# A change to a kernel

A Trainium2 kernel in Tile. Each change is traced through the code before it is run; then its result is given, and at the end why.

## The inputs

From the reference program:

~~~python
D_MODEL = 1024
BATCH = 1
SEQ = 1024
DEPTH = 1
CHUNK = 64
EPS = 1e-6
CONV_CH = D_MODEL
CONV_WIDTH = 31
SGU_CH = D_MODEL
SGU_GROUPS = 8
SGU_GROUP_CH = SGU_CH // SGU_GROUPS
SGU_BLOCK = 128
IN_WIDTH = 2 * CONV_CH + 2 * SGU_CH + 2 * D_MODEL
PEER_HEADS = 8
PEER_N_KEYS = 128
PEER_N_EXPERTS = PEER_N_KEYS * PEER_N_KEYS
PEER_TOPK = 16
PEER_D_KEY = 256
PEER_D_HALF = PEER_D_KEY // 2
PEER_TOKEN_BLOCK = 128
kernel_name = "hybrid_conv_sgu_peer_adaln_block"
_drawn_inputs = setup_inputs
def setup_inputs(seed: int = 0) -> dict:
    key = jax.random.key(seed)
    ks = jax.random.split(key, 24)
    f32 = jnp.float32
    L, D = DEPTH, D_MODEL
    def nrm(k, shape, scale):
        return jax.random.normal(k, shape, f32) * scale
    return {
        "x": nrm(ks[0], (BATCH, SEQ, D), 1.0),
        "c": nrm(ks[1], (BATCH, D), 1.0),
        "w_ada": nrm(ks[2], (L, D, 6 * D), 0.5 * D ** -0.5),
        "b_ada": nrm(ks[3], (L, 6 * D), 0.01),
        "g_norm1": 1.0 + nrm(ks[4], (L, D), 0.02),
        "w_in": nrm(ks[5], (L, D, IN_WIDTH), D ** -0.5),
        "conv_dw_w": nrm(ks[6], (L, CONV_WIDTH, CONV_CH), CONV_WIDTH ** -0.5),
        "conv_dw_b": nrm(ks[7], (L, CONV_CH), 0.01),
        "conv_ln_g": 1.0 + nrm(ks[8], (L, CONV_CH), 0.02),
        "conv_ln_b": nrm(ks[9], (L, CONV_CH), 0.01),
        "w_conv_out": nrm(ks[10], (L, CONV_CH, D), CONV_CH ** -0.5),
        "sgu_ln_g": 1.0 + nrm(ks[11], (L, SGU_CH), 0.02),
        "sgu_ln_b": nrm(ks[12], (L, SGU_CH), 0.01),
        "w_spatial": nrm(ks[13], (L, SGU_GROUPS, SGU_BLOCK, SGU_BLOCK), SGU_BLOCK ** -0.5),
        "b_spatial": 1.0 + nrm(ks[14], (L, SGU_GROUPS, SGU_BLOCK), 0.02),
        "w_sgu_out": nrm(ks[15], (L, SGU_CH, D), SGU_CH ** -0.5),
        "w_out": nrm(ks[16], (L, D, D), D ** -0.5),
        "g_norm2": 1.0 + nrm(ks[17], (L, D), 0.02),
        "w_query": nrm(ks[18], (L, D, PEER_HEADS * PEER_D_KEY), D ** -0.5),
        "sub_keys": nrm(ks[19], (L, PEER_HEADS, 2, PEER_N_KEYS, PEER_D_HALF), PEER_D_HALF ** -0.5),
        "expert_u": nrm(ks[20], (L, PEER_N_EXPERTS, D), D ** -0.5),
        "expert_v": nrm(ks[21], (L, PEER_N_EXPERTS, D), 1.0),
        "g_final": 1.0 + nrm(ks[22], (D,), 0.02),
    }
def setup_inputs(seed=0):
    import zlib
    import numpy as np
    out = dict(_drawn_inputs(seed))
    spreads = {}
    factors = {'g_norm1': 3.98,
     'conv_dw_b': 64.0,
     'conv_ln_g': 200.0,
     'conv_ln_b': 200.0,
     'sgu_ln_g': 99.017,
     'sgu_ln_b': 200.0,
     'b_spatial': 85.835,
     'g_final': 22.046,
     'g_norm2': 46.895}
    for name, (base, spread) in spreads.items():
        noise = np.random.default_rng([zlib.crc32(name.encode()), seed]).standard_normal(out[name].shape)
        drawn = base * np.exp(spread * noise) if base else spread * noise
        out[name] = jnp.asarray(drawn.astype(out[name].dtype))
    for name, factor in factors.items():
        out[name] = (out[name] * factor).astype(out[name].dtype)
    return out
~~~

## The kernel

This version passes the check below. Parts that the changes do not touch are left out, as marked.

~~~python
from contextlib import ExitStack
import concourse.bass as bass
import concourse.tile as tile
from concourse import mybir
from concourse.masks import make_identity
F32 = mybir.dt.float32
F32R = mybir.dt.float32r
BF16 = mybir.dt.bfloat16
I32 = mybir.dt.int32
U32 = mybir.dt.uint32
AF = mybir.ActivationFunctionType
OP = mybir.AluOpType
AX = mybir.AxisListType
P = 128
D = 1024
J = D // P
T = 1024
EPS = 1e-6
CW = 31
H = 8
K = 16
NEG = -3.0e38
NDT = 5
NA = T // P - NDT
NB = NDT * P
PIECE = NB // 2
BLOCKS = [(0,3),(3,2),(5,3)]
TC = 32
NCH = NB // TC
NST = 6
NRAW = 2
NSO = 2
NPG = 3
SACT = 0.7
NTK = 4
GI = 4
PATTERN = "rpprp" * 2
PRE = 4
RG = 160
RP = 1
NK = 6
NGB = 6
NZ = 4
LEAD = 1.0
DLEAD = 0.3
WSLACK = 7.0
ASLACK = 3.0
DSLACK = 1.0
DLAG = 1.0
def size(ap):
    n = 1
    for s in ap.shape[1:]:
        n *= s
    return n
class Plan:
    LAT = {"pe": 0.62, "dve": 0.15, "act": 0.16, "pool": 0.08, "dma": 0.9}
    def __init__(self, nc):
        self.nc = nc
        self.t = {"pe": 0.0, "dve": 0.0, "act": 0.0, "pool": 0.0, "dma": 0.0, "sp": 0.0}
        self.regs, self.rings = {}, {}
        self.bg, self.tasks, self.epoch = [], [], 0
        self.table = 0
        self.lead = LEAD
        self.late = False
    @property
    def now(self):
        return self.t["pe"]
    def _rec(self, ap):
# ... lines 69 to 83 left out
    def _span(ap):
        dims = list(ap.ap)
        if ap.tensor.shape[0] == P and dims[0][0] >= 1 and len(dims) > 1:
            dims = dims[1:]
            lo = ap.offset % max(1, ap.ap[0][0])
        else:
            lo = ap.offset
        return lo, lo + sum((c - 1) * s for s, c in dims) + 1
    def ready(self, ap, eng=None, write=False):
        base, w, r = self._rec(ap)
        lo, hi = self._span(ap)
        t = base
        for d in ((w, r) if write else (w,)):
            for (a, b, e), x in d.items():
                if x > t and a < hi and lo < b and not (e == eng and (write or e == "pe")):
                    t = x
        return t
    def op(self, eng, cost, outs, ins):
        t = self.t[eng]
        who = "dma" if eng == "sp" else eng
        for ap in ins:
            t = max(t, self.ready(ap, eng))
        for ap in outs:
            t = max(t, self.ready(ap, who, True))
        self.t[eng] = end = t + cost
        if eng == "sp":
            self.t["dma"] = end = max(end + 0.65, self.t["dma"]) + self.xfer
            eng = "dma"
        x = end + self.LAT[eng]
        for ap in ins:
            r = self._rec(ap)[2]
            r[self._span(ap) + (eng,)] = x
        for ap in outs:
            _, w, r = self._rec(ap)
            lo, hi = self._span(ap)
            for d in (w, r):
                for k in [k for k in d if lo <= k[0] and k[1] <= hi]:
                    del d[k]
            w[(lo, hi, eng)] = x
        return x
    def mm(self, ps, w, x, start, stop):
        n = size(x)
        self.nc.tensor.matmul(ps, w, x, start=start, stop=stop)
        if w.dtype == F32:
            c = max(n / 600, 0.213)
        elif w.dtype == BF16:
            c = max(n, 64) / 2400 + 0.0025
        else:
            c = max(n, 256) / 2400 + 0.0025
        return self.op("pe", c, [ps], [w, x])
    def tr(self, ps, x, ident):
        self.nc.tensor.transpose(ps, x, ident)
        return self.op("pe", 0.11, [ps], [x])
    def _v(self, outs, ins, n, f=1.0):
        return self.op("dve", (n * f + 66) / 960, outs, ins)
    def tt(self, out, a, b, op, f=1.0):
        self.nc.vector.tensor_tensor(out=out, in0=a, in1=b, op=op)
        return self._v([out], [a, b], size(out), f)
    def ts(self, out, a, s1, s2, op0, op1=None, f=0.5):
        if op1 is None:
            self.nc.vector.tensor_scalar(out, a, s1, s2, op0=op0)
        else:
            self.nc.vector.tensor_scalar(out, a, s1, s2, op0=op0, op1=op1)
        aps = [s for s in (s1, s2) if hasattr(s, "tensor")]
        return self.op("dve", (size(out) * f + 66) / 960 + 0.061 * len(aps), [out], [a] + aps)
    def stt(self, out, a, s, b, op0, op1, accum_out=None):
        kw = {} if accum_out is None else {"accum_out": accum_out}
        self.nc.vector.scalar_tensor_tensor(out, a, s, b, op0=op0, op1=op1, **kw)
        aps = [s] if hasattr(s, "tensor") else []
        return self.op("dve", (size(out) + 66) / 960 + 0.061 * len(aps), [out] + list(kw.values()), [a, b] + aps)
    def vcopy(self, out, a):
        self.nc.vector.tensor_copy(out, a)
        return self._v([out], [a], size(out), 0.5)
    def recip(self, x):
        self.nc.vector.reciprocal(x, x)
        return self._v([x], [x], size(x) * 4)
    def reduce(self, out, x, axis=AX.X):
        self.nc.vector.tensor_reduce(out=out, in_=x, op=OP.add, axis=axis)
        return self._v([out], [x], size(x))
    def act(self, out, a, func, accum_out=None, **kw):
        aps = [kw[k] for k in ("bias", "scale") if hasattr(kw.get(k), "tensor")]
        if accum_out is not None:
            self.nc.scalar.activation(out, a, func, accum_out=accum_out, **kw)
        else:
            self.nc.scalar.activation(out, a, func, **kw)
        sets = {AF.Sqrt: 1, AF.Sigmoid: 2, AF.Silu: 3, AF.Gelu_apprx_tanh: 4, AF.Exp: 5}
        load = sets.get(func, self.table) != self.table
        self.table = sets.get(func, self.table)
        return self.op("act", (size(out) + 112) / 1200 + 0.093 * len(aps) + 1.3 * load,
                       [out] + ([] if accum_out is None else [accum_out]), [a] + aps)
    def acopy(self, out, a):
        self.nc.scalar.copy(out, a)
        return self.op("act", (size(out) + 112) / 1200, [out], [a])
    def ew(self, out, a, b, op, slack=0.0):
        n = size(out)
        r = max(self.ready(x) for x in (a, b))
        r = max(r, self.ready(out, None, True))
        v = max(self.t["dve"], r) + n / 960
        g = max(self.t["pool"], r) + n * 2.25e-3
        if g < max(v, self.now + slack):
            self.nc.gpsimd.tensor_tensor(out=out, in0=a, in1=b, op=op)
            return self.op("pool", 0.13 + n * 2.13e-3, [out], [a, b])
        return self.tt(out, a, b, op)
    def sub(self, out, a, b, slack=0.0):
        return self.ew(out, a, b, OP.subtract, slack)
    def split(self, hi, lo, x, slack=0.0):
        yield self.ready(x)
        yield self.acopy(hi, x)
        yield self.sub(lo, x, hi.bitcast(F32), slack)
    def gathered(self, out, idx):
        t = self.op("pool", 1.04, [out], [idx])
        self.t["dma"] = max(t + 0.6, self.t["dma"]) + 1.456
        w = self._rec(out)[1]
        for k in w:
            w[k] = self.t["dma"] + self.LAT["dma"]
    def store(self, out, src):
        if not self.late:
            return self.load(out, src)
        self.nc.gpsimd.dma_start(out, src)
        x = self.op("pool", 1.0, [], [src])
        self.t["dma"] = x = max(x + 0.65, self.t["dma"]) + size(src) * 4 * src.shape[0] / 360e3
        self._rec(src)[2][self._span(src) + ("dma",)] = x + self.LAT["dma"]
        self._rec(out)[1][self._span(out) + ("dma",)] = x + self.LAT["dma"]
    def load(self, out, src):
        self.nc.sync.dma_start(out, src)
        self.xfer = size(out) * 4 * out.shape[0] / 360e3
        ok = lambda x: hasattr(x.tensor, "tag_meta")
        return self.op("sp", 0.45, [out] if ok(out) else [], [src] if ok(src) else [])
    def add(self, gen, urgent=False, free=False):
        g = [gen, 0.0, False, -1 if free else 0 if urgent else 1]
        self.bg.append(g)
        return g
    def task(self, gen):
        g = [gen, 0.0, True, self.epoch]
        self.tasks.append(g)
        self.step(g)
        return g
    def step(self, g):
        if not self.alive(g) or g[0].gi_running:
            return
        r = next(g[0], "end")
        if r == "end":
            (self.tasks if g[2] else self.bg).remove(g)
        else:
            g[1] = r or 0.0
# ... lines 229 to 245 left out
    def alive(self, g):
        return g in (self.tasks if g[2] else self.bg)
    def drain(self, gs, also=()):
        while any(self.alive(g) for g in gs):
            for g in sorted((g for g in (*gs, *also) if self.alive(g)), key=lambda g: g[1]):
                self.step(g)
                for x in list(self.tasks):
                    if x[1] <= self.t["dve"] and self.alive(x):
                        self.step(x)
    def flush(self, age=0):
        self.drain([g for g in self.tasks if g[3] <= self.epoch - age and g[3] >= 0])
def build(ctx, tc, I, O):
    nc = tc.nc
    out = O["out"]
    pl = Plan(nc)
    ctx.enter_context(tc.manual_schedule())
    dram = ctx.enter_context(tc.tile_pool(name="dram", bufs=1, space=bass.MemoryType.DRAM))
    rows_d = dram.tile([4, D], F32, name="rows_d")
    h1_d = dram.tile([T, D], F32, name="h1_d")
    n2_d = dram.tile([T - NB, D], F32, name="n2_d")
    n2t_d = dram.tile([P, J, NB], F32, name="n2t_d")
    sc_d = dram.tile([T, 16 * P], F32, name="sc_d")
    g_d = dram.tile([NCH, P, P * TC], F32, name="g_d")
    e_d = dram.tile([NA, P, P], I32, name="e_d")
    ga_d = dram.tile([NA, P, P], F32, name="ga_d")
    cst = ctx.enter_context(tc.tile_pool(name="cst", bufs=1))
    ident = cst.tile([P, P], F32, name="ident")
    make_identity(nc, ident)
    eps = cst.tile([P, 1], F32, name="eps")
    nc.vector.memset(eps, EPS)
    io16 = cst.tile([P, K, K], BF16, name="io16")
    nc.gpsimd.iota(io16, pattern=[[1, K], [0, K]], base=0, channel_multiplier=0,
                   allow_small_or_imprecise_dtypes=True)
    iorep = cst.tile([P, P, NTK], BF16, name="iorep")
# ... lines 280 to 282 left out
    def route(rp, t, dst):
        vals = rp.tile([P, H, 2, K], F32, name="vals", tag="vals")
        idx = rp.tile([P, H, 2, K], U32, name="idx", tag="idx")
# ... lines 286 to 299 left out
        def fetch(q):
            while (t, q) not in stored:
                yield pl.now + 1.0
            sc = rp.tile([P, 4, P], F32, name="sc", tag="sc", bufs=2)
            pl.load(sc, sc_d[t * P:(t + 1) * P, q * 512:(q + 1) * 512].rearrange("t (a b) -> t a b", a=4))
            scs.append(sc)
# ... lines 306 to 316 left out
        idb = rp.tile([P, H, 2, K], BF16, name="idb", tag="idb")
        pl.vcopy(idb, idx)
        cand = rp.tile([P, H, 64], F32, name="cand", tag="sc", bufs=2)
        s1, s2 = vals[:, :, 0, :], vals[:, :, 1, :]
# ... lines 321 to 326 left out
        s = rp.tile([P, H, K], F32, name="s", tag="s")
        pos = rp.tile([P, H, K], U32, name="pos", tag="pos")
# ... lines 329 to 332 left out
        ta = rp.tile([P, H, K], U32, name="ta", tag="ta")
        tb = rp.tile([P, H, K], U32, name="tb", tag="tb")
        r1 = rp.tile([P, H, K], F32, name="r1", tag="r1")
        r2 = rp.tile([P, H, K], F32, name="r2", tag="r2")
# ... lines 337 to 341 left out
        t2 = rp.tile([P, H, K], F32, name="t2", tag="ta")
# ... lines 343 to 349 left out
        for p, r, o in ((0, r1, i1f), (1, r2, i2f)):
            rb = rp.tile([P, H, K], BF16, name="rb", tag="tb")
            pl.vcopy(rb, r)
            shp = [P, H // 2, K, K]
            for q in range(2):
                hs = slice(q * H // 2, (q + 1) * H // 2)
                oh = rp.tile(shp, BF16, name="oh", tag="sc", bufs=2)
# ... lines 357 to 364 left out
        m = rp.tile([P, H], F32, name="m", tag="m")
# ... lines 366 to 370 left out
        z = rp.tile([P, H], F32, name="z", tag="zs")
# ... lines 372 to 374 left out
    class Scatter:
        NQ = P // NTK
        def __init__(self, sb, psp):
            self.sb, self.psp = sb, psp
            self.routed, self.tiles, self.pgs, self.evacd = [], [], {}, 0
            self.so, self.made = [], 0
            self.gens = [pl.add(self.prepare(), free=True), pl.add(self.produce()),
                         pl.add(self.multiply(), free=True), pl.add(self.evacuate(), free=True)]
        def prepare(self):
            for t in range(NDT):
# ... lines 385 to 388 left out
                gT = self.sb.tile([P, P], F32, name="gT", tag="gT")
                iB = self.sb.tile([P, 2, P], BF16, name="iB", tag="iB")
                gB = self.sb.tile([P, 3, P], BF16, name="gB", tag="gB")
                pg = self.psp.tile([P, 512], F32, name="pg", tag="pg")
# ... lines 393 to 401 left out
        def onehots(self, n):
            gB, iB = self.tiles[0]
            q = n % self.NQ
            sl = slice(q * NTK, (q + 1) * NTK)
            o1 = self.sb.tile([P, P, NTK], BF16, name="o1", tag="o1", bufs=2)
            o2 = self.sb.tile([P, P, NTK], BF16, name="o2", tag="o2", bufs=3)
            yield max([pl.ready(x, None, True) for x in (o1, o2)] + [pl.ready(iB), pl.ready(gB)])
            for a, o in enumerate((o1, o2)):
                pl.tt(o, iorep, iB[:, a, sl].unsqueeze(1).to_broadcast([P, P, NTK]), OP.is_equal, 0.5)
            return o1, o2, gB[:, :, sl]
        def scaled(self, o1, o2, g):
            so = self.sb.tile([P, 3, P, NTK], BF16, name="so", tag="so", bufs=NSO)
            yield max(pl.ready(o1), pl.ready(so, None, True))
            shp = [P, 3, P, NTK]
            pl.tt(so, o1.unsqueeze(1).to_broadcast(shp), g.unsqueeze(2).to_broadcast(shp), OP.mult, 0.5)
            return o2, so
# ... lines 418 to 434 left out
        def multiply(self):
            for n in range(NDT * self.NQ):
                while not self.so or n - self.evacd > NPG - 1:
                    yield pl.now + 0.1
                o2, so = self.so.pop(0)
                pg = self.psp.tile([P, 512], F32, name="pg", tag="pg").rearrange("p (t i) -> p t i", t=NTK)
                yield max(pl.ready(so), pl.ready(pg, None, True))
                for v in range(NTK):
                    for a in range(3):
                        pl.mm(pg[:, v, :], o2[:, :, v], so[:, a, :, v], a == 0, a == 2)
                self.pgs[n] = pg
        def evacuate(self):
            nq = TC // NTK
            for n in range(NDT * self.NQ):
                ch, q = divmod(n, nq)
                if q == 0:
                    sts = [self.sb.tile([P, P // 4, TC], F32, name="st", tag="st", bufs=NST) for _ in range(4)]
# ... lines 452 to 464 left out
    rp = ctx.enter_context(tc.tile_pool(name="rp", bufs=1))
    fctx = ExitStack()
    ap1 = fctx.enter_context(tc.tile_pool(name="ap1", bufs=1))
    ap = fctx.enter_context(tc.tile_pool(name="ap", bufs=1))
    fc = fctx.enter_context(tc.tile_pool(name="fc", bufs=1))
    wp = fctx.enter_context(tc.tile_pool(name="wp", bufs=2))
    tp = fctx.enter_context(tc.tile_pool(name="tp", bufs=4))
    sctx = ExitStack()
    gsb = sctx.enter_context(tc.tile_pool(name="gsb", bufs=1, side="right"))
    psp = fctx.enter_context(tc.tile_pool(name="psp", bufs=8 - NPG, space=bass.MemoryType.PSUM))
    pgp = sctx.enter_context(tc.tile_pool(name="pgp", bufs=NPG, side="right", space=bass.MemoryType.PSUM))
    def psum():
        return psp.tile([P, 512], F32, name="ps", tag="ps")
    def cload(name, shape):
        t_ = fc.tile(shape, F32, name=name)
        pl.load(t_, I[name])
        return t_
    def flat(w):
        return w.rearrange("p j c -> p (j c)")
    def weights():
        def w_v():
            for cb in range(2):
                for jq in range(4):
                    yield flat(I["w_v"][cb, jq])
# ... lines 489 to 514 left out
    def fetch_w():
        src = next(wsrc, None)
        if src is not None:
            raws.append(wp.tile([P, D], F32, name="raw", tag="raw", bufs=2))
            pl.load(raws[-1], src)
    def split_w():
        if raws:
            hi = wp.tile([P, D], F32R, name="whi", tag="whi", bufs=3)
            lo = wp.tile([P, D], F32R, name="wlo", tag="wlo", bufs=3)
            raw = raws.pop(0)
            def work():
                yield from pl.split(hi, lo, raw, WSLACK)
                fetch_w()
            ahead.append((hi, lo, pl.task(work())))
            ahead[-1][2][3] = -1
    def next_w():
        hi, lo, g = ahead.pop(0)
        pl.drain([g])
        split_w()
        return hi, lo
    def mm3(ps, wh, wl, xh, xl, first, last):
        pl.mm(ps, wh, xh, first, False)
        pl.mm(ps, wh, xl, False, False)
        pl.mm(ps, wl, xh, False, last)
    ada_todo = []
    def product(xh, xl, N):
        wh, wl = next_w()
        pl.epoch += 1
        pl.flush(2)
        ps = psum()
        for j in range(J):
            js = slice(j * P, (j + 1) * P)
            mm3(ps[:, :N], wh[:, js], wl[:, js], xh[:, j, :N], xl[:, j, :N], j == 0, j == J - 1)
            pl.tick()
        return ps
    def products_t(xh, xl, nt):
        for cb in range(2):
            pv = [psum() for _ in range(nt)]
# ... lines 553 to 565 left out
    ones = fc.tile([P, P], F32, name="ones")
    nc.vector.memset(ones, 1.0)
    pl.act(cT, cT, AF.Silu)
    mcol = fc.tile([P, 4, J], F32, name="mcol")
    def ada(ch):
        which, half = divmod(ch, 2)
        acc = tp.tile([P, 512], F32, name="acc", tag="acc", bufs=3)
        row = tp.tile([P, 512], F32, name="row", tag="acc", bufs=3)
        pl.load(row, I["b_ada"][ch:ch + 1, :].partition_broadcast(P))
        hs = slice(half * 512, (half + 1) * 512)
        raw = []
        def fetch(jq):
            if jq < 4:
                raw.append(gsb.tile([P, 2, 512], F32, name="aw", tag="st", bufs=NST))
                pl.load(raw[jq], I["w_ada"][ch, jq])
# ... lines 581 to 606 left out
        if which == 4:
            pl.load(acc, I["g2"][half:half + 1, :].partition_broadcast(P))
            yield pl.ready(acc)
            yield pl.stt(acc, row, 1.0, acc, OP.add, OP.mult)
            pl.load(rows_d[2:3, hs], acc[0:1, :])
        else:
            r = {2: 0, 5: 1, 3: 3}[which]
            pl.load(rows_d[r:r + 1, hs], row[0:1, :])
    def to_T(xn, hi, lo, sl, ca, cb, spill=None):
        nf = tp.tile([P, J, P], F32, name="nf", tag="t4k", bufs=2)
        yield pl.ready(xn)
        for b in range(2):
            pt = psum()
            for a in range(4):
                j = b * 4 + a
                pl.tr(pt[:, a * P:(a + 1) * P], xn[:, j * P:(j + 1) * P], ident)
            for a in range(4):
                j = b * 4 + a
                src = pt[:, a * P:(a + 1) * P]
                if pl.t["dve"] + DLAG < pl.t["act"]:
                    pl.ts(nf[:, j, :], src, mcol[:, ca, j:j + 1], mcol[:, cb, j:j + 1], OP.mult, OP.add, 1.0)
                else:
                    pl.act(nf[:, j, :], src, AF.Identity, bias=mcol[:, cb, j:j + 1], scale=mcol[:, ca, j:j + 1])
            js = slice(b * 4, b * 4 + 4)
            f = pl.acopy(hi[:, js, sl], nf[:, js, :])
        yield f
        if spill is not None:
            pl.load(spill, nf)
        f = pl.sub(lo[:, :, sl], nf, hi[:, :, sl].bitcast(F32), 2.0)
        yield f
    def norm_tile(x, o):
        yield pl.ready(x)
        sq = tp.tile([P, D], BF16, name="sq", tag="so", bufs=2)
        ss = tp.tile([P, 1], F32, name="ss", tag="ss")
        yield pl.act(sq, x, AF.Square, accum_out=ss)
        r = tp.tile([P, 1], F32, name="rstd", tag="rstd", bufs=4)
        yield pl.act(r, ss, AF.Sqrt, bias=eps, scale=1.0 / D)
        yield pl.recip(r)
        yield pl.act(o, x, AF.Copy, scale=r)
    def mix_tables(j):
        w = tp.tile([P, P], F32, name="ws", tag="ws", bufs=2)
        pl.load(w, I["ws"][j])
        def mask():
            yield pl.ready(w)
            nc.vector.memset(w[64:128, 0:64], 0.0)
            pl._v([w], [], 64, 0.5)
        pl.task(mask())
        t_ = tp.tile([P, P], F32, name="tg", tag="tg", bufs=2)
        pl.load(t_, I["bs"][j:j + 1, :].partition_broadcast(P))
        return w, t_
    NM = max(n for _, n in BLOCKS) * P
    def big(tag, dt=F32):
        pool = ap if tag[1] in "hl" else ap1
        return pool.tile([P, J, NM], dt, name=tag, tag=tag)
    def small(name="ts"):
        return tp.tile([P, NM], F32, name=name, tag="ts", bufs=5)
    pairs = [("nh", "nl"), ("gh", "gl")]
    def pair(k):
        return [big(n, F32R) for n in pairs[k % 2]]
    def norm_in(t0, nt, k, res):
        xn = ap1.tile([P, NM // P, D], F32, name="xn", tag="act")
        xs = []
        def fetch(t):
            if t < nt:
                xs.append(tp.tile([P, D], F32, name="x", tag="t4k", bufs=2))
                pl.load(xs[t], I["x"][(t0 + t) * P:(t0 + t + 1) * P, :])
        fetch(0)
        fetch(1)
        for t in range(nt):
            yield from norm_tile(xs[t], xn[:, t, :])
            fetch(t + 2)
        while pieces:
            yield pl.now + 0.5
        res.extend(pair(k))
        for t in range(nt):
            yield from to_T(xn[:, t, :], *res, slice(t * P, (t + 1) * P), 1, 0)
    def v_of(nh, nl, nt):
        v = ap1.tile([P, NM // P, D], F32, name="v", tag="act")
# ... lines 685 to 687 left out
        def norm(t):
            st = tp.tile([P, 2, 6], F32, name="bst", tag="bst")
# ... lines 690 to 694 left out
            mv = tp.tile([P, 2], F32, name="mv", tag="mv")
            nc.vector.bn_aggr(out=mv, in_=st)
            yield pl._v([mv], [st], 12)
            r = tp.tile([P, 1], F32, name="rstd", tag="rstd", bufs=4)
# ... lines 699 to 704 left out
    def conv(zc, zs, done, N, free, res, k):
        for j in range(J):
# ... lines 707 to 710 left out
            odd = tp.tile([P, NM], F32, name="odd", tag="odd", bufs=1)
# ... lines 712 to 719 left out
            pl.ew(accs[0], accs[0], accs[1], OP.add, ASLACK)
            done.append(j)
        yield pl.ready(zc[:, J - 1, :N])
        ps = psum()
        for j in range(J):
# ... lines 725 to 742 left out
        rz = small()
        yield pl.act(rz[:, :N], pq[:, :N], AF.Sqrt, bias=eps)
        pl.recip(rz[:, :N])
        for j in range(J):
            pl.ew(zc[:, j, :N], zc[:, j, :N], rz[:, :N], OP.mult, ASLACK)
            pl.act(zc[:, j, :N], zc[:, j, :N], AF.Silu, bias=cols[:, 3, j:j + 1], scale=cols[:, 2, j:j + 1])
            yield
        while not free:
            yield pl.now + 1.0
        res.extend(pair(k))
        for j in range(J):
            yield from pl.split(res[0][:, j, :N], res[1][:, j, :N], zc[:, j, :N], ASLACK)
    class Conv:
        def __init__(self, b, nn):
            self.N, self.nn = BLOCKS[b][1] * P, nn
            self.zs, self.done, self.free, self.out = {}, [], [], []
            self.zc = big("zc")
            self.gen = pl.add(conv(self.zc, self.zs, self.done, self.N, self.free, self.out, b + 1), True)
        def glu(self, j):
            N = self.N
# ... lines 763 to 766 left out
            def rest():
                yield max(pl.ready(sg), pl.ready(pv))
                while len(self.done) < j - NZ + 1:
                    pl.step(self.gen)
                z = tp.tile([P, CW - 1 + NM], F32, name="z", tag="z", bufs=NZ)
                pl.vcopy(z[:, :CW - 1], ztail[:, j, :])
                pl.tt(z[:, CW - 1:CW - 1 + N], pv[:, :N], sg[:, :N], OP.mult)
                pl.vcopy(ztail[:, j, :], z[:, N:N + CW - 1])
                self.zs[j] = z
            pl.task(rest())
    def front(b, nn, v, cv):
        t0, nt = BLOCKS[b]
        nxt = BLOCKS[b + 1] if b + 1 < len(BLOCKS) else None
        N = nt * P
        nh, nl = nn
        tk = lambda t: slice((t0 + t) * P, (t0 + t + 1) * P)
        gh, gl = pair(b + 1)
        pend = []
        def mix(j, pu, ws, tg):
            ps = psum()
            pm, pt = ps[:, :N], ps[:, 512 - P:]
            for t in range(nt):
                pl.mm(pm[:, t * P:(t + 1) * P], v[:, t, j * P:(j + 1) * P], ws, True, True)
            pl.mm(pt, ones, ws, True, True)
            pl.task(mixed(j, pu, pm, pt, tg))
        def mixed(j, pu, pm, pt, tg):
            yield max(pl.ready(pt), pl.ready(tg))
            pl.stt(tg, pt, cols[:, 5, j:j + 1], tg, OP.mult, OP.add)
            mx = small()
            pl.stt(mx[:, :N].rearrange("p (a b) -> p a b", a=nt), pm.rearrange("p (a b) -> p a b", a=nt),
                   cols[:, 4, j:j + 1], tg.unsqueeze(1).to_broadcast([P, nt, P]), OP.mult, OP.add)
            pl.tt(mx[:, :N], mx[:, :N], pu[:, :N], OP.mult)
            yield from pl.split(gh[:, j, :N], gl[:, j, :N], mx[:, :N], ASLACK)
        if b == 0:
# ... lines 801 to 812 left out
        mg = big("act")
        def merge(m, py, sg):
            yield max(pl.ready(py), pl.ready(sg))
            pl.tt(mg[:, m, :N], py[:, :N], sg[:, :N], OP.mult)
# ... lines 817 to 832 left out
        mh, ml = pair(b)
        def merge2(m, py):
            sg = small()
            yield pl.ready(py)
            pl.tt(sg[:, :N], py[:, :N], sga[:, m, :N], OP.mult)
            pl.ew(mg[:, m, :N], mg[:, m, :N], sg[:, :N], OP.add, ASLACK)
            yield from pl.split(mh[:, m, :N], ml[:, m, :N], mg[:, m, :N], ASLACK)
# ... lines 840 to 848 left out
        h1 = ap1.tile([P, NM // P, D], F32, name="h1", tag="zc")
# ... lines 850 to 852 left out
        def gate1(cb):
            g1s.append(tp.tile([P, 512], F32, name="g1r", tag="acc", bufs=3))
            pl.load(g1s[cb], rows_d[0:1, cb * 512:(cb + 1) * 512].partition_broadcast(P))
        gate1(0)
        def residual(t, cb, po):
            hs = slice(cb * 512, (cb + 1) * 512)
            tmp = tp.tile([P, 512], F32, name="tmpo", tag="so", bufs=2)
            yield pl.ready(po)
            pl.tt(tmp, po, g1s[cb], OP.mult)
            if t + 1 == nt and cb == 0:
                gate1(1)
            pl.ew(h1[:, t, hs], h1[:, t, hs], tmp, OP.add, ASLACK)
        def n2_T(t):
            yield pl.ready(h1[:, t, :])
            pl.load(h1_d[tk(t), :], h1[:, t, :])
            yield from norm_tile(h1[:, t, :], xn[:, t, :])
            pl.drain(ada_todo[:2])
            yield from to_T(xn[:, t, :], n2h, n2l, slice(t * P, (t + 1) * P), 3, 2,
                            n2t_d[:, :, tk(t)] if t0 + t < NDT else None)
        def n2_rows(t):
            a2 = tp.tile([P, D], F32, name="a2", tag="t4k", bufs=2)
            pl.load(a2, rows_d[2:3, :].partition_broadcast(P))
            yield max(pl.ready(a2), pl.ready(xn[:, t, :]))
            f = pl.ew(a2, xn[:, t, :], a2, OP.mult, ASLACK)
            s2 = tp.tile([P, D], F32, name="s2", tag="t4k", bufs=2)
            pl.load(s2, rows_d[3:4, :].partition_broadcast(P))
            yield max(f, pl.ready(s2))
            yield pl.ew(a2, a2, s2, OP.add, ASLACK)
            r = (t0 + t - NDT) * P
            pl.load(n2_d[r:r + P, :], a2)
        def rows():
            for t in range(max(0, NDT - t0), nt):
                yield from n2_rows(t)
        for cb, po in products_t(mh, ml, nt):
            for t in range(nt):
                pl.task(residual(t, cb, po[t]))
        pl.flush()
        n2h, n2l = pair(b)
        xn = big("sga").rearrange("p j n -> p (j n)").rearrange("p (t d) -> p t d", d=D)
# ... lines 892 to 904 left out
        def scores(q4, a, qT, sk):
# ... lines 906 to 908 left out
            def store():
                yield pl.ready(ps)
                so = tp.tile([P, NM // P, P], F32, name="so", tag="so", bufs=2)
                yield pl.acopy(so[:, :nt, :], ps[:, :N].rearrange("p (t k) -> p t k", t=nt))
                c = (4 * q4 + a) * P
                pl.store(sc_d[t0 * P:(t0 + nt) * P, c:c + P].rearrange("(t p) k -> p t k", p=P), so[:, :nt, :])
                if a == 3:
                    stored.update((t0 + t, q4) for t in range(nt))
            pl.task(store())
        for q4 in range(4):
            sk = tp.tile([P, 4, P], F32, name="sk", tag="acc", bufs=3)
# ... lines 920 to 929 left out
        pl.late = not nxt
        scores(*last.pop())
        pl.flush()
        pl.late = False
# ... lines 934 to 936 left out
    onesd = fc.tile([P, P], F32, name="onesd")
    nc.vector.memset(onesd, 1.0 / D)
    ztail = fc.tile([P, J, CW - 1], F32, name="ztail")
# ... lines 940 to 958 left out
    for ch in range(4):
        acc = tp.tile([P, 512], F32, name="acc", tag="acc", bufs=3)
# ... lines 961 to 972 left out
        row = tp.tile([P, 512], F32, name="row", tag="acc", bufs=3)
# ... lines 974 to 982 left out
    def rest_of_ada(i, chs):
        while any(pl.alive(g) for g in ada_todo[:i]):
            yield pl.now + 1.0
        for ch in chs:
            yield from ada(ch)
# ... lines 988 to 990 left out
    def routes():
        for t in range(NDT):
            while len(sct.routed) > 1:
                yield pl.now + 1.0
            r = [rp.tile([P, P], F32, name=n, tag=n, bufs=2) for n in ("gate", "i1f", "i2f")]
            yield from route(rp, t, r)
            sct.routed.append(r)
        for a in range(NA):
# ... lines 999 to 1002 left out
            r = [rp.tile([P, P], F32, name=n, tag=n, bufs=2) for n in ("gate", "i1f", "i2f")]
            yield from route(rp, NDT + a, r)
            e = rp.tile([P, P], I32, name="e", tag="s")
# ... lines 1006 to 1015 left out
    pl.lead = DLEAD
    def final(pool, tmp, sq, y, t):
        g2 = tmp()
        pl.load(g2, rows_d[1:2, :].partition_broadcast(P))
        yield pl.ready(g2)
        pl.tt(y, y, g2, OP.mult)
        h = tmp()
        pl.load(h, h1_d[t * P:(t + 1) * P, :])
        yield from final2(pool, sq, y, h, None, t, tmp)
    def final2(pool, sq, y, h, gf, t, tmp=None):
# ... lines 1026 to 1030 left out
        ss = pool.tile([P, 1], F32, name="fss", tag="fss", bufs=4)
        yield f
        yield pl.act(sq(), y, AF.Square, accum_out=ss)
        r = pool.tile([P, 1], F32, name="rstd", tag="rstd", bufs=4)
        yield pl.act(r, ss, AF.Sqrt, bias=eps, scale=1.0 / D)
# ... lines 1036 to 1040 left out
    dq1 = dctx.enter_context(tc.tile_pool(name="dq1", bufs=1))
    dq = dctx.enter_context(tc.tile_pool(name="dq", bufs=1))
    dp = dctx.enter_context(tc.tile_pool(name="dp", bufs=1))
    pa = dctx.enter_context(tc.tile_pool(name="pa", bufs=1, space=bass.MemoryType.PSUM))
    pr = dctx.enter_context(tc.tile_pool(name="pr", bufs=8 - 1 - NK, space=bass.MemoryType.PSUM))
    def row_order():
        for i in range(P + 1):
            if i < P:
                yield "u", i
            if i:
                yield "v", i - 1
    class Rows:
        def __init__(self):
            self.order = row_order()
            self.raw, self.two, self.queue = {}, {}, []
            self.fetch()
        def fetch(self):
            k = next(self.order, None)
            if k is not None:
                self.raw[k] = dq1.tile([P, D], F32, name="raw", tag="raw", bufs=NRAW)
                x, i = k
                pl.load(self.raw[k], flat(I["uT"][i]) if x == "u" else I["v"][i * P:(i + 1) * P, :])
        def split(self, x, i):
            if i >= P:
                return
            nb = 2 if x == "u" else 4
            hi = (dq1 if x == "u" else dp).tile([P, D], F32R, name=x + "h", tag=x + "h", bufs=nb)
            lo = (dq if x == "u" else dp).tile([P, D], F32R, name=x + "l", tag=x + "l", bufs=nb)
            while (x, i) not in self.raw:
                pl.drain([self.two[self.queue[0][1]][2]])
            raw = self.raw.pop((x, i))
            e = [False, (x, i)]
            self.queue.append(e)
            def work():
                yield from pl.split(hi, lo, raw, DSLACK)
                e[0] = True
                while self.queue and self.queue[0][0]:
                    self.queue.pop(0)
                    self.fetch()
            self.two[x, i] = hi, lo, pl.task(work())
        def get(self, x, i):
            hi, lo, g = self.two[x, i]
            pl.drain([g])
            return hi, lo
    def load_g(q):
        gts = []
        for hf in range(2):
            gt = dp.tile([P, NCH // 2, GI * TC], F32, name="gt", tag="gt", bufs=4)
            pl.load(gt, g_d[hf * NCH // 2:(hf + 1) * NCH // 2, :, q * GI * TC:(q + 1) * GI * TC]
                    .rearrange("c p x -> p c x"))
            gts.append(gt)
        return gts
    def gathers():
        keep = dctx.enter_context(tc.tile_pool(name="keep", bufs=1))
        ra = [(keep.tile([P, P], I32, name=f"e{a}"), keep.tile([P, P], F32, name=f"ga{a}"),
               keep.tile([P, P], F32, name=f"aa{a}")) for a in range(NA)]
        ga = dctx.enter_context(tc.tile_pool(name="ga", bufs=1))
# ... lines 1098 to 1100 left out
        def finish(y, a):
            yield from final(ga, tmp, sq, y, NDT + a)
            ended.add(a)
# ... lines 1104 to 1123 left out
        def issue():
            n = len(order) - 1
            a, ph, k = order[n]
            w = ga.tile([P, D], F32, name="w", tag="w", bufs=NGB)
            nc.gpsimd.indirect_dma_start(out=w, out_offset=None, in_=I["v" if ph else "u"],
                                         in_offset=bass.IndirectOffsetOnAxis(ap=ra[a][0][:, k:k + 1], axis=0))
            pl.gathered(w, ra[a][0])
            rows[n] = w
        def tmp():
            if len(order) < 2 * NA * P:
                return ga.tile([P, D], F32, name="ft", tag="ft")
            return ga.tile([P, D], F32, name="ft", tag="w", bufs=NGB)
        def sq():
            return ga.tile([P, D], BF16, name="scr", tag="scr")
        n2 = ya = None
        for n in range(2 * NA * P):
# ... lines 1140 to 1149 left out
            if ph == 0 and k == 0:
                n2 = ga.tile([P, D], F32, name="n2", tag="n2")
# ... lines 1152 to 1156 left out
            elif k == 0:
                ya = ga.tile([P, D], F32, name="ya", tag="n2" if a == NA - 1 else "ya")
# ... lines 1159 to 1168 left out
    gs, nfs = [], []
    for j in range(J):
        tag = ("hh", "hl")[j % 2]
        nfs.append(dq1.tile([P, NB], F32, name="nfr", tag=tag, bufs=4))
    rows_ = Rows()
    rows_.split("u", 0)
    n2h = dq.tile([P, J, NB], F32R, name="n2h", tag="n2h")
    n2l = dq.tile([P, J, NB], F32R, name="n2l", tag="n2l")
# ... lines 1177 to 1186 left out
    NR = len(units) - NK
    yb = dp.tile([P, NR, 512], F32, name="yb")
    pkeep = []
    def scattered():
        pl.drain(sct.gens, [rg])
        sctx.close()
        pk = dctx.enter_context(tc.tile_pool(name="pk", bufs=1, space=bass.MemoryType.PSUM))
        pkeep.extend(pk.tile([P, 512], F32, name=f"pk{i}") for i in range(NK))
        pl.step(pl.add(gathers(), True))
        g_all[0][:] = load_g(0)
        g_all[1][:] = load_g(1)
# ... lines 1198 to 1203 left out
    def u_piece(s, b, uh, ul, ge=None):
# ... lines 1205 to 1207 left out
        if n < 2 * PRE and n % 2:
            pp = pr.tile([P, 512], F32, name="pr", tag="pr")
        else:
            pp = pa.tile([P, 512], F32, name="pa", tag="pa")
        gts = g_all[s // GI]
        bs = slice(b * PIECE, (b + 1) * PIECE)
# ... lines 1214 to 1217 left out
        hh, hl, ts_ = hs_[s]
# ... lines 1219 to 1221 left out
        if ge is None:
            ge = dp.tile([P, PIECE], F32, name="ge", tag="ge", bufs=3)
        def gated():
            yield pl.ready(pp)
            f = pl.act(ge, pp[:, :PIECE], AF.Gelu_apprx_tanh)
            out_of.append(1)
            while gts[b] is None:
                yield max(pl.now, pl.t["dve"]) + 0.3
            yield max(f, pl.ready(gts[b]))
            gv = ge.rearrange("p (c t) -> p c t", t=TC)
            pl.tt(gv, gv, gts[b][:, :, (s % GI) * TC:(s % GI + 1) * TC], OP.mult)
            yield from pl.split(hh[:, bs], hl[:, bs], ge, 4.0)
            gating.remove(g)
# ... lines 1235 to 1238 left out
    def u_row(s):
        hs_[s] = (dq1.tile([P, NB], F32R, name="hh", tag="hh", bufs=4),
                  dq1.tile([P, NB], F32R, name="hl", tag="hl", bufs=4), [])
        return rows_.get("u", s)
    def add_y(x, ps, first):
        yield pl.ready(ps)
        if first:
            pl.vcopy(yb[:, x, :], ps)
        else:
            pl.tt(yb[:, x, :], yb[:, x, :], ps, OP.add)
    def v_unit(pr_, x):
        t, dh = units[x]
        sl, ds_ = slice(t * P, (t + 1) * P), slice(dh * 512, (dh + 1) * 512)
        if x < NR:
            while len(adds) > 8 - 2 - NK:
                pl.drain([adds.pop(0)])
            ps = pr.tile([P, 512], F32, name="pr", tag="pr")
# ... lines 1256 to 1272 left out
    def final_loads():
        for k, src in (("g2", rows_d[1:2, :]), ("gf", I["gf"][0:1, :])):
            last[k] = dq1.tile([P, D], F32, name=k, tag="raw", bufs=NRAW)
            pl.load(last[k], src.partition_broadcast(P))
        last["y"] = dq.tile([P, NDT, D], F32, name="yf", tag="n2h")
        last["h"] = dq.tile([P, NDT, D], F32, name="hf", tag="n2l")
        for t in range(NDT):
            pl.load(last["h"][:, t, :], h1_d[t * P:(t + 1) * P, :])
    def end(t, gs):
        while any(pl.alive(g) for g in gs):
            yield pl.now + 0.1
        y = last["y"][:, t, :]
        xs = [x for x in range(len(units)) if units[x][0] == t]
        srcs = [pkeep[x - NR] if x >= NR else yb[:, x, :] for x in xs]
        yield max(pl.ready(a) for a in srcs + [last["g2"]])
        for x, a in zip(xs, srcs):
            ds_ = slice(units[x][1] * 512, (units[x][1] + 1) * 512)
            pl.tt(y[:, ds_], a, last["g2"][:, ds_], OP.mult)
        yield from final2(dp, lambda: dq1.tile([P, D], BF16, name="fsq", tag="hl", bufs=4), y,
                          last["h"][:, t, :], last["gf"], t)
    def first_rows():
        ges = [None, None]
        for _ in range(2):
            x = dp.tile([P, D], F32, name="gex", tag="vl", bufs=4)
# ... lines 1297 to 1334 left out
        for b, xs in enumerate((vu[:cut], vu[cut:])):
# ... lines 1336 to 1347 left out
    def mt(w):
        return w.reshape(J, P, w.shape[1] // P, P).transpose(2, 1, 0, 3)
    def rt(w):
        return w.reshape(4, 2, P, w.shape[1] // 512, 512).transpose(3, 0, 2, 1, 4)
    def col(x):
        return x.reshape(J, P).T
# ... lines 1354 to 1378 left out
def kernel(**inputs):
    import concourse.bacc as bacc
    from concourse.bass_utils import run_bass_kernel_spmd
    nc = bacc.Bacc("TRN2", target_bir_lowering=False, num_devices=1)
    arrays = layout(inputs)
    aps = {k: nc.dram_tensor(f"in_{k}", a.shape, mybir.dt.from_np(a.dtype), kind="ExternalInput").ap()
           for k, a in arrays.items()}
    o = nc.dram_tensor("out_0", (T, D), F32, kind="ExternalOutput").ap()
    with tile.TileContext(nc) as tc, ExitStack() as ctx:
        build(ctx, tc, aps, {"out": o})
    r = run_bass_kernel_spmd(nc, [{f"in_{k}": a for k, a in arrays.items()}], core_ids=[0])
    return r.results[0]["out_0"].reshape(1, T, D)
~~~

## The check

Each version is built for the chip and then run in the instruction-level simulator with its race detector on. The run must end, and the outputs must be finite and agree with the reference within bounds. A version can fail by a data race, a semaphore race, a deadlock, NaN or inf, wrong values, a read of memory that it has not written, or a refusal by the build. The simulator fills memory that was never written with NaN and refuses most reads of bytes that still belong to an earlier tile. Tile gives a tile its slot at its first write; tiles of one tag take their slots in the order in which the code first writes them, while other ready work may be reordered; a deadlock over slots is found when the kernel is built.

## Change 1, to the kernel above

~~~diff
--- before.py
+++ after.py
@@ -31,7 +31,6 @@
 NRAW = 2
 NSO = 2
 NPG = 3
-SACT = 0.7
 NTK = 4
 GI = 4
 PATTERN = "rpprp" * 2
@@ -43,9 +42,6 @@
 NZ = 4
 LEAD = 1.0
 DLEAD = 0.3
-WSLACK = 7.0
-ASLACK = 3.0
-DSLACK = 1.0
 DLAG = 1.0
 def size(ap):
     n = 1
@@ -135,7 +131,7 @@
         self.nc.tensor.transpose(ps, x, ident)
         return self.op("pe", 0.11, [ps], [x])
     def _v(self, outs, ins, n, f=1.0):
-        return self.op("dve", (n * f + 66) / 960, outs, ins)
+        return self.op("dve", (n * f + 139) / 960, outs, ins)
     def tt(self, out, a, b, op, f=1.0):
         self.nc.vector.tensor_tensor(out=out, in0=a, in1=b, op=op)
         return self._v([out], [a, b], size(out), f)
@@ -145,12 +141,12 @@
         else:
             self.nc.vector.tensor_scalar(out, a, s1, s2, op0=op0, op1=op1)
         aps = [s for s in (s1, s2) if hasattr(s, "tensor")]
-        return self.op("dve", (size(out) * f + 66) / 960 + 0.061 * len(aps), [out], [a] + aps)
+        return self.op("dve", (size(out) * f + 139) / 960 + 0.061 * len(aps), [out], [a] + aps)
     def stt(self, out, a, s, b, op0, op1, accum_out=None):
         kw = {} if accum_out is None else {"accum_out": accum_out}
         self.nc.vector.scalar_tensor_tensor(out, a, s, b, op0=op0, op1=op1, **kw)
         aps = [s] if hasattr(s, "tensor") else []
-        return self.op("dve", (size(out) + 66) / 960 + 0.061 * len(aps), [out] + list(kw.values()), [a, b] + aps)
+        return self.op("dve", (size(out) + 139) / 960 + 0.061 * len(aps), [out] + list(kw.values()), [a, b] + aps)
     def vcopy(self, out, a):
         self.nc.vector.tensor_copy(out, a)
         return self._v([out], [a], size(out), 0.5)
@@ -174,22 +170,14 @@
     def acopy(self, out, a):
         self.nc.scalar.copy(out, a)
         return self.op("act", (size(out) + 112) / 1200, [out], [a])
-    def ew(self, out, a, b, op, slack=0.0):
-        n = size(out)
-        r = max(self.ready(x) for x in (a, b))
-        r = max(r, self.ready(out, None, True))
-        v = max(self.t["dve"], r) + n / 960
-        g = max(self.t["pool"], r) + n * 2.25e-3
-        if g < max(v, self.now + slack):
-            self.nc.gpsimd.tensor_tensor(out=out, in0=a, in1=b, op=op)
-            return self.op("pool", 0.13 + n * 2.13e-3, [out], [a, b])
+    def ew(self, out, a, b, op):
         return self.tt(out, a, b, op)
-    def sub(self, out, a, b, slack=0.0):
-        return self.ew(out, a, b, OP.subtract, slack)
-    def split(self, hi, lo, x, slack=0.0):
+    def sub(self, out, a, b):
+        return self.tt(out, a, b, OP.subtract)
+    def split(self, hi, lo, x):
         yield self.ready(x)
         yield self.acopy(hi, x)
-        yield self.sub(lo, x, hi.bitcast(F32), slack)
+        yield self.sub(lo, x, hi.bitcast(F32))
     def gathered(self, out, idx):
         t = self.op("pool", 1.04, [out], [idx])
         self.t["dma"] = max(t + 0.6, self.t["dma"]) + 1.456
@@ -523,7 +511,7 @@
             lo = wp.tile([P, D], F32R, name="wlo", tag="wlo", bufs=3)
             raw = raws.pop(0)
             def work():
-                yield from pl.split(hi, lo, raw, WSLACK)
+                yield from pl.split(hi, lo, raw)
                 fetch_w()
             ahead.append((hi, lo, pl.task(work())))
             ahead[-1][2][3] = -1
@@ -632,7 +620,7 @@
         yield f
         if spill is not None:
             pl.load(spill, nf)
-        f = pl.sub(lo[:, :, sl], nf, hi[:, :, sl].bitcast(F32), 2.0)
+        f = pl.sub(lo[:, :, sl], nf, hi[:, :, sl].bitcast(F32))
         yield f
     def norm_tile(x, o):
         yield pl.ready(x)
@@ -717,7 +705,7 @@
                 pl.stt(acc, z[:, i:i + N], cw[:, j, i:i + 1], acc, OP.mult, OP.add)
                 if i % 2 == 0:
                     yield
-            pl.ew(accs[0], accs[0], accs[1], OP.add, ASLACK)
+            pl.ew(accs[0], accs[0], accs[1], OP.add)
             done.append(j)
         yield pl.ready(zc[:, J - 1, :N])
         ps = psum()
@@ -744,14 +732,14 @@
         yield pl.act(rz[:, :N], pq[:, :N], AF.Sqrt, bias=eps)
         pl.recip(rz[:, :N])
         for j in range(J):
-            pl.ew(zc[:, j, :N], zc[:, j, :N], rz[:, :N], OP.mult, ASLACK)
+            pl.ew(zc[:, j, :N], zc[:, j, :N], rz[:, :N], OP.mult)
             pl.act(zc[:, j, :N], zc[:, j, :N], AF.Silu, bias=cols[:, 3, j:j + 1], scale=cols[:, 2, j:j + 1])
             yield
         while not free:
             yield pl.now + 1.0
         res.extend(pair(k))
         for j in range(J):
-            yield from pl.split(res[0][:, j, :N], res[1][:, j, :N], zc[:, j, :N], ASLACK)
+            yield from pl.split(res[0][:, j, :N], res[1][:, j, :N], zc[:, j, :N])
     class Conv:
         def __init__(self, b, nn):
             self.N, self.nn = BLOCKS[b][1] * P, nn
@@ -796,7 +784,7 @@
             pl.stt(mx[:, :N].rearrange("p (a b) -> p a b", a=nt), pm.rearrange("p (a b) -> p a b", a=nt),
                    cols[:, 4, j:j + 1], tg.unsqueeze(1).to_broadcast([P, nt, P]), OP.mult, OP.add)
             pl.tt(mx[:, :N], mx[:, :N], pu[:, :N], OP.mult)
-            yield from pl.split(gh[:, j, :N], gl[:, j, :N], mx[:, :N], ASLACK)
+            yield from pl.split(gh[:, j, :N], gl[:, j, :N], mx[:, :N])
         if b == 0:
             cv = Conv(b, nn)
         for j in range(J):
@@ -835,8 +823,8 @@
             sg = small()
             yield pl.ready(py)
             pl.tt(sg[:, :N], py[:, :N], sga[:, m, :N], OP.mult)
-            pl.ew(mg[:, m, :N], mg[:, m, :N], sg[:, :N], OP.add, ASLACK)
-            yield from pl.split(mh[:, m, :N], ml[:, m, :N], mg[:, m, :N], ASLACK)
+            pl.ew(mg[:, m, :N], mg[:, m, :N], sg[:, :N], OP.add)
+            yield from pl.split(mh[:, m, :N], ml[:, m, :N], mg[:, m, :N])
         for m in range(J):
             py = product(yh, yl, N)
             pl.task(merge2(m, py))
@@ -861,7 +849,7 @@
             pl.tt(tmp, po, g1s[cb], OP.mult)
             if t + 1 == nt and cb == 0:
                 gate1(1)
-            pl.ew(h1[:, t, hs], h1[:, t, hs], tmp, OP.add, ASLACK)
+            pl.ew(h1[:, t, hs], h1[:, t, hs], tmp, OP.add)
         def n2_T(t):
             yield pl.ready(h1[:, t, :])
             pl.load(h1_d[tk(t), :], h1[:, t, :])
@@ -873,11 +861,11 @@
             a2 = tp.tile([P, D], F32, name="a2", tag="t4k", bufs=2)
             pl.load(a2, rows_d[2:3, :].partition_broadcast(P))
             yield max(pl.ready(a2), pl.ready(xn[:, t, :]))
-            f = pl.ew(a2, xn[:, t, :], a2, OP.mult, ASLACK)
+            f = pl.ew(a2, xn[:, t, :], a2, OP.mult)
             s2 = tp.tile([P, D], F32, name="s2", tag="t4k", bufs=2)
             pl.load(s2, rows_d[3:4, :].partition_broadcast(P))
             yield max(f, pl.ready(s2))
-            yield pl.ew(a2, a2, s2, OP.add, ASLACK)
+            yield pl.ew(a2, a2, s2, OP.add)
             r = (t0 + t - NDT) * P
             pl.load(n2_d[r:r + P, :], a2)
         def rows():
@@ -1072,7 +1060,7 @@
             e = [False, (x, i)]
             self.queue.append(e)
             def work():
-                yield from pl.split(hi, lo, raw, DSLACK)
+                yield from pl.split(hi, lo, raw)
                 e[0] = True
                 while self.queue and self.queue[0][0]:
                     self.queue.pop(0)
@@ -1230,7 +1218,7 @@
             yield max(f, pl.ready(gts[b]))
             gv = ge.rearrange("p (c t) -> p c t", t=TC)
             pl.tt(gv, gv, gts[b][:, :, (s % GI) * TC:(s % GI + 1) * TC], OP.mult)
-            yield from pl.split(hh[:, bs], hl[:, bs], ge, 4.0)
+            yield from pl.split(hh[:, bs], hl[:, bs], ge)
             gating.remove(g)
         g = pl.task(gated())
         gating.append(g)
~~~

### Trace

1. The diff, hunk by hunk.
 - Constants `SACT`, `WSLACK`, `ASLACK` and `DSLACK` go. They name no buffer.
 - `_v`, `ts` and `stt`: the cost constant goes from 66 to 139. This feeds `pl.t["dve"]` only.
 - `ew`: the GpSimd branch and the `slack` parameter go; it now returns `self.tt(...)`.
 - `sub` calls `tt` directly; `split` loses `slack`.
 - Call sites: `split_w` (tags `whi`, `wlo`, `raw`), `to_T` (`hi`, `lo`, `nf`), `conv` (`accs`, `zc`, `rz`, pair tiles), `mixed` (`gh`, `gl`), `merge2` (`mg`, `sg`, `mh`, `ml`), `residual` (`h1`, `tmp`), `n2_rows` (`a2`, `s2`), `Rows.split` (`uh`, `ul`, `vh`, `vl`), `gated` (`hh`, `hl`). Each drops its last argument.
 - No tile, tag, `bufs`, shape, index or PSUM bank is altered.

2. Names. Does any printed line still use a removed constant or pass a fifth argument to `ew`? Printed calls of `ew` are in `conv`, `merge2`, `residual` and `n2_rows`; all are in the diff with four arguments. Calls of `split` are in `split_w`, `conv`, `mixed`, `merge2`, `Rows.split` and `gated`; all now have three. Calls of `sub` are in `split` and `to_T`; both fit. `SACT` has no printed use. Left-out lines (`further`, `final2`, `gathers`, `scaled`'s neighbour `produce`) cannot be checked, and no guess is made about them. `Scatter.scaled` is printed and uses `pl.tt` only. Closed for the printed text.

3. Operand legality on VectorE. The new instruction is always `nc.vector.tensor_tensor(out=out, in0=a, in1=b, op=op)`.
 - `lo` is F32R, `x` is F32 and `hi.bitcast(F32)` is F32: the same operands that the old fallback `return self.tt(out, a, b, op)` issued, so the form is one the builder meets already.
 - Is either input in PSUM? In `to_T`, `nf` is an SBUF tile of `tp`. In `residual`, the PSUM operand `po` is read by `pl.tt(tmp, po, g1s[cb], OP.mult)`, and the later `ew` takes `h1` and `tmp`, both SBUF. In `merge2`, `py` is likewise consumed by a prior `tt`. In `conv`, `rz` is a `small()` SBUF tile, written from `pq`.
 - Two SBUF inputs starting in different quadrants can hang, as the Trainium skill says on the VectorE page. Every tile here has P = 128 rows and is sliced on later dims only, so both inputs start at partition 0.
 The operands are legal.

4. In-place updates. `pl.ew(mg, mg, sg, OP.add)` writes exactly the bytes it reads, as do `a2`, `zc`, `h1` and `accs[0]`. Does a double-port mode disturb the order? The VectorE page of the Trainium skill gives `tensor_tensor` only the 1x and 2x_1P modes; fp32 gets 1x, so each element is read before its own write, and the overlap is total rather than shifted. Values are unchanged.

5. Ordering between engines. Moving an instruction from Pool to DVE removes some cross-engine edges and adds others. Take `split`: ScalarE writes `hi`, DVE reads it and writes `lo`, and TensorE reads both. Tile follows each tile's accesses and emits waits from them, so the edge ScalarE to DVE exists. The chain `tt(mx)`, `acopy(hi)`, `tt(lo)` puts a DVE write before a DVE read of `mx`; the DVE page warns that same-engine read-after-write needs a semaphore. Tile emits that dependency, and the kernel has DVE chains of this kind in `conv`'s `stt` runs on `acc`. `manual_schedule` fixes emission order, not dependencies; nothing printed suppresses them. No hand-written semaphore appears, so there is no increment or wait to upset.

6. Does a change of cost alter emission order so that slots deadlock? `op` sets `self.t["dve"]` higher: for n = 1024, (1024 + 139)/960 = 1.21 rather than 1.14. The former Pool work also lands on that clock. Readiness yields change, so generators step at other times. The structural guards need testing.
 - `split_w`: `whi`/`wlo` have three slots. First trip: hi0 is written when raw0 is ready, and `fetch_w()` follows the `lo` write, so `raw` (two slots) is requested only after its reader was issued. Middle trip: `next_w` pops one entry, does `pl.drain([g])`, then `split_w()` creates the next, before the matmuls of the popped tile are issued. With three slots, how many live pairs exist depends on the prefill, which is left out. If the task steps before those matmuls, its order in DVE and ScalarE queues could block on TensorE, while TensorE's own operands were already split by the drain; so the wait leads forward. The last trip has `src is None`, and `raws` stays empty.
 - `Rows`: `raw` has `NRAW` = 2. `work` marks `e[0] = True`, and the `while self.queue and self.queue[0][0]` loop pops in order, then fetches. If a later row finishes first, the fetch is held until the earlier is done, so raw tiles are fetched in order whatever the clock. `get` drains the needed task. `while (x, i) not in self.raw` drains the queue head, so it always progresses.

7. Continuing with waits in Python.
 - `Conv.glu.rest`: `while len(self.done) < j - NZ + 1: pl.step(self.gen)`. At j = 3 the bound is 0; at j = 4 it is 1; at j = 7 it is 4. So `z` (four slots) is requested only after the conv that reads the slot's earlier tile was emitted. `done.append(j)` comes after the final `ew`, now on DVE, so the condition holds regardless of cost.
 - `gated`: `while gts[b] is None` yields time-based values until `load_g` fills it in `scattered`. That does not depend on which engine does the split. `hh`/`hl` have four slots and `ge` three; `u_piece` throttling with `gating` is partly left out.
 - `n2_rows`: `a2` and `s2` share `t4k` (2 slots) with `nf`. `a2` is loaded, `s2` is loaded after the first multiply is issued, and `a2`'s reader `pl.load(n2_d...)` follows. A `to_T` running alongside could take a slot, as before; its `nf` readers end with `sub`, which does not wait for `n2_rows`. Whether `rows` overlaps `to_T` lies in lines left out.
 - `residual`: `tmp` on tag `so` (2 slots) is written and read without a yield between, so interleaving cannot split the pair.

8. Pool queue. With elementwise work gone, Pool carries `indirect_dma_start`, set-up work such as `iota` and, when `late`, `dma_start` stores. Could a store now run too early? `so` is written by `acopy` and the store reads it, a tracked dependency; `stored.update` follows in emission order. Removing Pool work only makes `t["pool"]` smaller, so gathers can be issued earlier. `w` has `NGB` = 6 slots, and a seventh waits on its reader; the pacing in `gathers` is left out.

9. Space and numerics. No pool grows, so no sum is needed. Subtraction, add and multiply in fp32 on DVE match the fallback's formulas, and `hi`/`lo` rounding is unchanged.

10. Weighing. The riskiest new access is DVE's subtract in `split`, reading `hi` fresh from ScalarE and writing a reused `lo` slot; Tile's dependency tracking orders it, and `self.queue[0][0]` with `pl.drain([g])` keeps slot order. The remaining risk is a slot deadlock from shifted interleaving, or a leftover name in unseen lines; neither is shown by the printed code. The forecast is a pass.

Verdict before the run: it passes the check (chance of passing: 84 in 100).

### Result

The version deadlocked.

~~~text
DeadlockException: Deadlock detected!
Tile nf_3425 (needed by I-3472, InstTensorScalarPtr from kernel.py::142) is waiting for a slot of tag 't4k' of pool 'tp' (bufs=2); all of that tag's slots are held by nf_3424, nf_3446.
If the tiles on a line above must be live at the same time, raise bufs= for their tag or give some of them another tag.
  line 1375, in kernel: with tile.TileContext(nc) as tc, ExitStack() as ctx:
~~~

## Trying a fix

Tile nf_3425 needs a `t4k` slot for its first write, I-3472, the `tensor_scalar` of `pl.ts` in `to_T` (`TensorScalarPtr`); nf_3424 and nf_3446 hold both slots. `to_T` writes `nf`, copies it to `hi`, then does `yield f` before `pl.sub` reads `nf` last. Up to three `n2_T` tasks can run interleaved, so a third DVE write can be emitted while two tiles still lack their `sub`. Change 1's `sub`, now always `tt`, puts those reads behind I-3472 in the DVE queue; on Pool they could still run. A repair must emit each `nf`'s last reader before another task steps; dropping that yield does so without more space. `n2_rows` has the same gap: `a2` and `s2` can hold both slots across a yield before their DVE add.

~~~diff
--- before.py
+++ after.py
@@ -618,5 +618,4 @@
             js = slice(b * 4, b * 4 + 4)
             f = pl.acopy(hi[:, js, sl], nf[:, js, :])
-        yield f
         if spill is not None:
             pl.load(spill, nf)
@@ -862,8 +861,7 @@
             pl.load(a2, rows_d[2:3, :].partition_broadcast(P))
             yield max(pl.ready(a2), pl.ready(xn[:, t, :]))
-            f = pl.ew(a2, xn[:, t, :], a2, OP.mult)
+            pl.ew(a2, xn[:, t, :], a2, OP.mult)
             s2 = tp.tile([P, D], F32, name="s2", tag="t4k", bufs=2)
             pl.load(s2, rows_d[3:4, :].partition_broadcast(P))
-            yield max(f, pl.ready(s2))
             yield pl.ew(a2, a2, s2, OP.add)
             r = (t0 + t - NDT) * P
~~~

From its first write to its `sub`, each `nf` is now emitted without a yield, so a later `nf` waits only on instructions already queued. In `n2_rows` only `a2` spans a yield, which leaves one slot. No tile grows. The risk is a second deadlock hidden behind this one, in `ts`, `ge` or `vl`, whose last DVE readers or writers also moved from Pool, or in a left-out user of `t4k`. A pass is more likely than not. Chance of passing: 66 in 100.

The patched version passed the check.

The run confirms that the patched version builds and passes; it was not run on a chip. The patch cures the fault, but the `n2_rows` hunk was not tested alone. DVE's queue may now wait for ScalarE's copy or the `s2` load. "A repair must emit" is too strict: a third `t4k` slot, or another tag, is the way that the message names, if the space allows it. "Up to three `n2_T` tasks" rests partly on left-out calls. "waits only on instructions already queued" is too wide: `norm_in` keeps `x` tiles on `t4k` across yields around `pl.recip`, so an `nf` may still wait on an `x` tile whose last reader is not yet queued.

## Why change 1 failed

The rule comes from Tile's slots and an in-order engine queue: a first write must not stand, in one queue, ahead of the last reader that would free its slot, or ahead of work that this reader waits for. Before the change `ew` could choose Pool for that reader. For 1024 elements it did so when `g < v`, meaning DVE's start was over about 1.24 µs later than Pool's (2.304 against 1.067), or through the 2.0 slack. The change also moved the modelled clocks, which order the bodies; the message does not separate the two effects.

On a chip. The build stops while the instructions are being ordered, so no program exists and nothing reaches a chip.

The trace in hindsight. Step 7 reached the tag and left it: "its `nf` readers end with `sub`, which does not wait for `n2_rows`". It weighed `n2_rows` against `to_T`, never three `to_T` bodies against one another. It also took the `sub` as free to run.

Step 6 asked the right question about emission order but tried it only on `whi`/`wlo` and `raw`. Step 5 looked at data edges and not at queue position. Step 1 said that the new cost constant feeds `pl.t["dve"]` only; `op` also records `end + self.LAT[eng]` for each operand, and the generators yield those times through `ready`. Step 10 named a slot deadlock from shifted interleaving and then set it aside as not shown by the printed code, although `to_T` shows how it can arise. Step 8 said that removing Pool work only makes `t["pool"]` smaller; `op` starts from the operands' `ready` times, so later DVE work can also push that clock up.

The printed code held the warning: `bufs=2`, a yield between the first write of `nf` and its `sub`, `BLOCKS` entries of three tiles, and an `n2_T(t)` that handles one tile (its calls are in lines left out). The arithmetic of steps 6 and 7 stands: 1.21 against 1.14, and the bounds for `z`.

To carry over. When a change moves the last reader of a pooled tile, or work that this reader waits for, to the queue that also issues first writes of that tag, count how many bodies can be between first write and last reader at once, and compare with `bufs`. Under a manual order steered by modelled clocks, do this for every tag whose body yields in between.
